# A change to a kernel

A Trainium2 kernel in raw Bass. Each change is traced through the code before it is run; then its result is given, and at the end why.

## The inputs

From the reference program:

~~~python
D_MODEL = 2048
BATCH = 1
SEQ = 128
DEPTH = 1
DEC_BATCH = 1
DEC_SEQ = 512
PAST_LEN = 128
GRID_W = 64
N_MOD = 6
EPS = 1e-6
GLA_HEADS = 4
GLA_DK = D_MODEL // 16
GLA_DV = D_MODEL // 8
GLA_KW = GLA_HEADS * GLA_DK
GLA_VW = GLA_HEADS * GLA_DV
GLA_RANK = 16
GLA_TAU = 16.0
GLA_CHUNK = 64
SWA_HEADS = 16
SWA_KV_HEADS = 4
SWA_GROUP = SWA_HEADS // SWA_KV_HEADS
SWA_HEAD_DIM = 64
SWA_QW = SWA_HEADS * SWA_HEAD_DIM
SWA_KVW = SWA_KV_HEADS * SWA_HEAD_DIM
WINDOW = 128
SWA_BLOCK = 128
ROPE_BASE = 10000.0
N_EXPERTS = 16
EXPERT_FF = D_MODEL // 2
CAPACITY_FACTOR = 2
IN_WIDTHS = (GLA_KW, GLA_KW, GLA_VW, GLA_VW, GLA_RANK, GLA_RANK, SWA_QW, SWA_KVW, SWA_KVW, D_MODEL, D_MODEL)
IN_DIM = 2 * GLA_KW + 2 * GLA_VW + 2 * GLA_RANK + SWA_QW + 2 * SWA_KVW + 2 * D_MODEL
kernel_name = 'hybrid_gla_swa_ec_diffusion_step'
~~~

The reference program's inputs, by name, type and shape:

~~~text
x_prompt: float32 [1, 128, 2048]
x_sample: float32 [1, 512, 2048]
state_gla_fwd: float32 [1, 1, 4, 128, 256]
state_gla_bwd: float32 [1, 1, 4, 128, 256]
cache_k: float32 [1, 1, 128, 4, 64]
cache_v: float32 [1, 1, 128, 4, 64]
c: float32 [1, 2048]
c_ctx: float32 [2048]
w_mod: float32 [1, 2048, 12288]
b_mod: float32 [1, 12288]
g_norm1: float32 [1, 2048]
w_in: float32 [1, 2048, 8736]
w_dec_f: float32 [1, 16, 512]
b_dec_f: float32 [1, 512]
w_dec_b: float32 [1, 16, 512]
b_dec_b: float32 [1, 512]
g_gla: float32 [1, 1024]
attn_sink: float32 [1, 16]
w_branch_a: float32 [1, 1024, 2048]
w_branch_b: float32 [1, 1024, 2048]
w_out: float32 [1, 2048, 2048]
g_norm2: float32 [1, 2048]
w_router: float32 [1, 2048, 16]
w_exp_gate: float32 [1, 16, 2048, 1024]
w_exp_up: float32 [1, 16, 2048, 1024]
w_exp_down: float32 [1, 16, 1024, 2048]
g_final: float32 [2048]
~~~

## The kernel

This version passes the check below. Parts that the changes do not touch are left out, as marked.

~~~python
from contextlib import ExitStack
import numpy as np
import concourse.bass as bass
from concourse import mybir
F32 = mybir.dt.float32
F32R = mybir.dt.float32r
I32 = mybir.dt.int32
U32 = mybir.dt.uint32
ALU = mybir.AluOpType
ACT = mybir.ActivationFunctionType
AX = mybir.AxisListType
ds = bass.ds
P = 128
D = 2048
KT = D // P
LAT, CTX = 512, 128
TOK = LAT + CTX
NT = TOK // P
EPS = 1e-6
BANK = 512
# ... lines 21 to 27 left out
NE, FF = 16, 1024
FT = FF // P
CAP_L = 2 * LAT // NE
CAP_C = 2 * CTX // NE
CAP = CAP_L + CAP_C
# ... lines 33 to 41 left out
SLOT = 2048
# ... lines 43 to 60 left out
EXP_G = 3 * 8
X1_BANKS = (5, 6, 7, 2, 3, 4)
XW = D + 16
PLACE = (0, 3, 1, 4, 2)
ROWS = 3 * 16
ESLOTS = 8
# ... lines 67 to 71 left out
SP = 4
AHEAD = 3
# ... lines 74 to 92 left out
    before = np.where(i[None, :] >= i[:, None], 0.0, -1e30)
    after = np.where(i[None, :] <= i[:, None], 0.0, -1e30)
# ... lines 95 to 113 left out
        self.eng, self.sem, self.base, self.n = eng, sem, 0, 0
    def step(self, ins):
        ins.then_inc(self.sem, 1)
        self.n += 1
        self.eng.wait_ge(self.sem, self.base + self.n)
# ... lines 119 to 126 left out
def build(nc, T):
# ... lines 128 to 137 left out
    x_out = [T["y_sample"][0], T["y_prompt"][0]]
# ... lines 139 to 145 left out
    with ExitStack() as ctx:
        def sb(name, shape, dt=F32):
            return ctx.enter_context(nc.sbuf_tensor(name, shape, dt))
        def sem(name):
            return ctx.enter_context(nc.semaphore(name))
        ps = ctx.enter_context(nc.psum_tensor("ps", [P, 8, BANK], F32))
# ... lines 152 to 167 left out
        gidx = sb("gidx", [CAP, 1], U32)
# ... lines 169 to 172 left out
        def area(at, *dims):
            n = int(np.prod(dims))
            v = ar[:, at:at + n]
            if len(dims) == 2:
                v = v.rearrange("p (a b) -> p a b", a=dims[0])
            if len(dims) == 3:
                v = v.rearrange("p (a b c) -> p a b c", a=dims[0], b=dims[1])
            return v
# ... lines 181 to 185 left out
        junk, junk2 = area(8 * D, D), area(10752, D)
        xrow = area(9 * D, NT, D)
        cond = area(14 * D, P)
# ... lines 189 to 231 left out
        x1 = area(0, NT, D)
        gt1 = area(13312, 2, D)
# ... lines 234 to 236 left out
        arows = cst[:, P:P + D]
# ... lines 238 to 241 left out
        gt2 = area(28240, D)
# ... lines 243 to 253 left out
        flip = cst[0:CAP_L, C_FLIP:C_FLIP + CAP_L]
        vals, idxf = area(26496, CAP), area(26576, CAP)
        idxu = area(26656, CAP).bitcast(U32)
        xs = area(0, XW)
        xsT = split_area("split_xsT", XW, 2, KT, CAP)
        hidT = split_area("split_hidT", XW + 2560, 2, FT, CAP)
        hid = area(XW + 3840, FF)
        ye = area(XW + 4864, D)
        spE = split_area("split_experts", XW + 6912, SP, 2, SLOT)
        exp_slot = [ring[:, 0, :], ring[:, 1, :]] + [hT_area(i * SLOT, SLOT) for i in range(5)] + [area(XW + 6912 + SP * 2 * SLOT, SLOT)]
# ... lines 264 to 270 stand in the diff
        slot_used = sem("slots_used")
        exp_ready = [sem(f"expert_slot_ready{s}") for s in range(ESLOTS)]
        piece_high, piece_ready, piece_used = sem("pieces_high"), sem("pieces_ready"), sem("pieces_used")
        xs_first, up_half = sem("xs_first_transposed"), sem("up_half_product_then_last_banks")
        mT_st, mT_free, mT_ld, xs_h, xs_l, hd_h = (sem("merged_stored"), sem("merged_free"), sem("merged_loaded"),
                                                   sem("xs_high"), sem("xs_low"), sem("hidden_high_then_last_rows_squared"))
        s_condT, s_condS, s_cond0, s_bg, s_eps = (sem("cond_transposed"), sem("cond_silu"), sem("cond_cleared"),
                                                  sem("cond_bias_copied"), sem("eps_set_then_squares_by_dve"))
# ... lines 279 to 310 left out
        n2_sq, n2_h, n2_tr, n2_cp, n2_st, lg_pe = (sem("x1_squares_summed_then_rooted"), sem("xs_normed"), sem("x1_transposed"),
                                                   sem("x1T_copied"), sem("x1_scaled_stored"), sem("logits_by_chunk"))
        af_e, af_r, af_tr, af_cp, tk_d, tk_tr, tk_cp = (sem("aff_exp"), sem("aff_rows"), sem("aff_transposed"),
                                                        sem("aff_copied"), sem("topk"), sem("topk_transposed"), sem("topk_ready"))
        gi_cp, xs_ld, xs_tr = sem("gather_index"), sem("xs_then_last_rows_gathered"), sem("xs_transposed")
        hd_s, hd_r, hd_tr, hd_cp, ye_r, ye_st = (
            sem("gate_silu"), sem("hidden_then_last_rows_summed"), sem("hidden_transposed"), sem("hidden_copied_then_last_squares_summed"),
            sem("expert_out"), sem("expert_added"))
# ... lines 319 to 324 stand in the diff
        def gate_split(sp, n, q, lo, hi):
            first = GATE_PIECES[q][0]
            def mod_sums(k):
                dve = sp.eng
                for r in MOD_ROWS[first + k]:
                    m, kk = r // 4, r % 4
                    part, row, g = m // 4, r % KT, G_GATE + mod_place(m)
# ... lines 332 to 336 left out
                    for who in range(2):
                        acc, c = mod_acc[2 * part + who], cond32[:, row, who:who + 1]
                        if row == 0:
                            dve.tensor_scalar(acc, v, c, None, ALU.mult).then_inc(z_rd, 1)
                        else:
                            dve.wait_ge(z_rd, n * 96 + (2 * GH + 32 * part + 2 * row + who))
                            dve.scalar_tensor_tensor(acc, v, c, acc, ALU.mult, ALU.add).then_inc(z_rd, 1)
# ... lines 344 to 348 left out
        def gate1_rows(dve, i, k):
            for at, place in enumerate(GATE1_AT):
                if place != (i, k):
                    continue
# ... lines 353 to 357 left out
                for who in range(2):
                    acc, c = gate1_acc[block][:, who, :], cond32[:, row, who:who + 1]
                    if row == 0:
                        dve.tensor_scalar(acc, v, c, None, ALU.mult).then_inc(m1_add, 1)
                    else:
                        dve.wait_ge(m1_add, 2 * at + who)
                        dve.scalar_tensor_tensor(acc, v, c, acc, ALU.mult, ALU.add).then_inc(m1_add, 1)
# ... lines 365 to 390 left out
        def copy_pT(act, u):
            for i, _ in enumerate(unit_keys(units[u][0])[1]):
# ... lines 393 to 396 left out
                act.activation(pT_of(u, i), ps[:, turned_bank(n), :], ACT.Copy).then_inc(pt_cp, 1)
        def copy_o(act, u):
            t, g = units[u]
            act.wait_ge(pv_pe, u + 1)
            act.activation(swT[:, 2 * g:2 * g + 2, t * P:(t + 1) * P],
                           ps[:, 6, 0:2 * P].rearrange("p (c q) -> p c q", c=2), ACT.Copy).then_inc(pv_cp, 1)
# ... lines 403 to 406 left out
        hid_parts = parts((0, 2, 0, 4), (4, 3, 0, 4))
        def bank_done(eng, done, before, b, last):
            if b < 4:
                eng.wait_ge(done, before * 4 + (b + 1))
            else:
                eng.wait_ge(piece_used, last + (SP + 1))
        class Split:
            def __init__(self, eng, high):
                self.eng, self.high = eng, high
            def pieces(self, first, turn, granule, gturn, src, lo, hi, beside=None):
                for k in range(lo, hi):
                    s, g = (first + k) % SP, granule(k) if callable(granule) else granule + k // 4
                    raw = ring[:, g % SLOTS, :].rearrange("p (k n) -> p k n", k=4)[:, k % 4, :]
                    if self.high:
                        if k % 4 == 0:
                            self.eng.wait_ge(slot_ready[g % SLOTS], gturn * 16 + 16 * (g // SLOTS + 1))
                        self.eng.wait_ge(piece_used, turn + (first + k + 1))
                        self.eng.activation(spW[:, s, 0, :], raw, ACT.Copy)
                        self.eng.activation(spX[:, s, 0, :], (src[k] if type(src) is dict else src[:, k, :]), ACT.Copy).then_inc(piece_high, 1)
# ... lines 426 to 434 left out
            def first_weights(self, k):
                s, raw = k % SP, first_w[:, k // 4, (k % 4) * BANK:(k % 4 + 1) * BANK]
                if self.high:
                    if k % 4 == 0:
                        self.eng.wait_ge(x_ld[k // 4], 32)
                    self.eng.wait_ge(piece_used, P_A + k + 1)
                    self.eng.activation(spW[:, s, 0, :], raw, ACT.Copy).then_inc(first_high, 1)
# ... lines 442 to 444 left out
            def first_tokens(self, k):
                s = k % SP
                if self.high:
                    self.eng.activation(spX[:, s, 0, :], hT[:, k, :], ACT.Copy).then_inc(piece_high, 1)
# ... lines 449 to 452 left out
            def second_weights(self, k):
                s, raw = k % SP, second_w[k // 4][:, (k % 4) * BANK:(k % 4 + 1) * BANK]
                if self.high:
                    if k % 4 == 0:
                        self.eng.wait_ge(x_ld[k // 4], 48)
                    self.eng.wait_ge(piece_used, P_A + KT + k + 1)
                    self.eng.activation(spW[:, s, 0, :], raw, ACT.Copy).then_inc(first_high, 1)
# ... lines 460 to 462 left out
            def second_tokens(self, k):
                s = k % SP
                if self.high:
                    self.eng.wait_ge(h_m, KT + k + 1)
                    self.eng.activation(spX[:, s, 0, :], hT[:, k, :], ACT.Copy).then_inc(piece_high, 1)
# ... lines 468 to 475 left out
        def _(sync):
# ... lines 477 to 489 left out
            for m in (1, 0):
                for q in range(SECTIONS):
                    for j in range(4):
                        cols = slice(m * D + q * BANK, m * D + (q + 1) * BANK)
# ... lines 494 to 513 left out
            with sync.Fori(0, 4) as n:
                for j in range(12):
# ... lines 516 to 521 left out
                    cols = ds(n * BANK + 5 * D, BANK) if j >= 8 else ds(n * (2 * BANK) + (3 * D + j // 4 * BANK), BANK)
# ... lines 523 to 526 left out
            def expert(e, j):
                sync.wait_ge(piece_ready, e * EXP_G + (P_EXP + j + 1 - ESLOTS))
                sync.sem_inc(loads_issued, 1)
                at, out = ds(e, 1), exp_slot[j % ESLOTS]
                if j < 16:
                    src = (w_eg, w_eu)[j // 8][at, j % 8, :, :, :].squeeze(0)
                    sync.dma_start(k2(out), src).then_inc(exp_ready[j % ESLOTS], 16)
                else:
                    sync.dma_start(out, w_ed[at, :, j - 16, :].squeeze(0)).then_inc(exp_ready[j % ESLOTS], 16)
# ... lines 536 to 538 left out
            sync.wait_ge(piece_used, SP + P_EXP)
# ... lines 540 to 553 left out
        def _(pool):
# ... lines 555 to 558 left out
            def mod_load(dst, who, part, s, n=P):
                pool.dma_start(dst, row_bcast(mod_dram[who, part * D:(part + 1) * D], n)).then_inc(s, 16)
# ... lines 561 to 563 left out
            for who in range(2):
                pool.dma_start(mod_dram[who:who + 1, 2 * D:6 * D], T["b_mod"][0:1, 2 * D:6 * D]).then_inc(mb_ld, 16)
# ... lines 566 to 580 left out
            pool.wait_ge(piece_used, SP + 4 * KT)
# ... lines 582 to 629 left out
            pool.wait_ge(piece_used, SP + P_OUT)
# ... lines 631 to 636 left out
            pool.dma_start(arows[0:2, :], mod_dram[:, 4 * D:5 * D]).then_inc(ar_ld, 16)
            for half in range(4):
                cols = slice(half * BANK, (half + 1) * BANK)
                g = g2_half[0:2, :]
                pool.dma_start(g, row_bcast(T["g_norm2"][0, cols], 2)).then_inc(ar_ld, 16)
                pool.wait_ge(ar_ld, 16 * (half + 2))
                pool.tensor_scalar(arows[0:2, cols], arows[0:2, cols], 1.0, None, ALU.add).then_inc(ar_f, 1)
                pool.wait_ge(ar_f, 2 * half + 1)
                pool.tensor_tensor(arows[0:2, cols], arows[0:2, cols], g, ALU.mult).then_inc(ar_f, 1)
                pool.wait_ge(ar_f, 2 * half + 2)
            pool.dma_start(mod_dram[:, 4 * D:5 * D], arows[0:2, :]).then_inc(ar_st, 16)
# ... lines 648 to 660 left out
            def store_x1(n):
                pool.wait_ge(wo_ev, NT * (n + 1))
                cols = slice(n * BANK, (n + 1) * BANK)
                pool.dma_start(y_dram.rearrange("(t p) d -> p t d", p=P)[:, :, cols], x1[:, :, cols]).then_inc(x1_st, 16)
            def store_scaled(n):
                pool.wait_ge(x1_sc, NT * (n + 1))
                cols = slice(n * BANK, (n + 1) * BANK)
                v = x1[:, :, cols] if n < 3 else xa3
                pool.dma_start(h2_dram.rearrange("(t p) d -> p t d", p=P)[:, :, cols], v).then_inc(n2_st, 16)
# ... lines 670 to 672 left out
            for who in range(2):
                pool.dma_start(shift_rows[KT * who:KT * who + KT, :], mod_dram[who, 3 * D:4 * D].rearrange("(k p) -> k p", p=P))\
# ... lines 675 to 685 left out
            r_out = h2_dram.rearrange("(t p) d -> p t d", p=P)[:, :, D:XW]
# ... lines 687 to 690 left out
            def gather(col):
                pool.tensor_copy(gidx[:, :], col).then_inc(gi_cp, 1)
            def gather_rows():
                pool.indirect_dma_start(xs[0:CAP, :], None, h2_dram, bass.IndirectOffsetOnAxis(ap=gidx[:, :], axis=0))\
# ... lines 695 to 705 left out
            mod_load(gt2[0:CAP_L, :], 0, 5, g2_ld, CAP_L)
            mod_load(gt2[CAP_L:CAP, :], 1, 5, g2_ld, CAP_C)
            pool.wait_ge(slot_used, SLOTS + G_OUT + 16)
            pool.dma_start(gfin, row_bcast(T["g_final"])).then_inc(gf_ld, 16)
            def add_rows(e):
                pool.wait_ge(ye_r, e + 2)
                pool.sem_inc(loads_issued, 1)
                pool.indirect_dma_start(y_dram, bass.IndirectOffsetOnAxis(ap=sidx[:, :], axis=0), ye[0:CAP, :], None,
# ... lines 714 to 737 left out
            gather(idxT[0:CAP, NE:NE + 1])
            pool.wait_ge(gi_cp, NE + 1)
            pool.indirect_dma_start(y_part, None, y_dram, bass.IndirectOffsetOnAxis(ap=sidx[:, :], axis=0)).then_inc(xs_ld, 16)
            for t in range(2, NT):
                pool.wait_ge(piece_ready, (NE - 1) * EXP_G + (P_EXP + 16 + t - 2 + 1))
                load_y(t)
            for t in range(NT):
# ... lines 745 to 755 stand in the diff
            for dr in range(2):
                pool.wait_ge(st_out[dr], 16 * GH)
        @block.tensor
        def _(pe):
            def slot(first, turn):
                s = first % SLOTS
                pe.wait_ge(slot_ready[s], turn * 16 + 16 * (first // SLOTS + 1))
                return ring[:, s, :]
            pe.sem_inc(slot_used, SLOTS)
            pe.sem_inc(piece_used, SP)
# ... lines 766 to 825 left out
            def product(first, turn, n_k, bank_free, done, between=None, first_order=None, lo=0, hi=None):
                for k in range(lo, n_k if hi is None else hi):
# ... lines 828 to 837 left out
                    mm.then_inc(piece_used, 1)
                    if between is not None:
                        between(k)
            def product_T(first, turn, bank_free, done, between=None):
                for k in range(KT):
# ... lines 843 to 859 left out
                    mm.then_inc(piece_used, 1)
# ... lines 861 to 1111 left out
            def mod_sum(n, part, bank_copied=None):
# ... lines 1113 to 1116 left out
                for i in range(4):
                    cols = slice(i % 2 * 2 * P, (i % 2 + 1) * 2 * P)
# ... lines 1119 to 1217 left out
            def turned_rows(i, v):
                pe.transpose(ps[0:CAP_L, 7, i * ROWS:(i + 1) * ROWS], v[0:ROWS, 0:CAP_L], ident[0:ROWS, 0:ROWS]).then_inc(tk_tr, 1)
            def prompt_rows(i, v):
                return pe.matmul(ps[CAP_L:CAP, 7, i * ROWS:(i + 1) * ROWS], v[0:ROWS, 0:CAP_C], ident[0:ROWS, 0:ROWS],
# ... lines 1222 to 1228 left out
            pe.matmul(ps[0:CAP_L, 6, 0:2 * NE], flip, tkT[0:CAP_L, :, NE:2 * NE], start=True, stop=True).then_inc(tk_tr, 1)
            mm = prompt_rows(1, idxf)
            mm = pe.transpose(ps[0:CAP_C, 7, 2 * ROWS:3 * ROWS], idxf[0:ROWS, 0:CAP_C], ident[0:ROWS, 0:ROWS])
            mm.then_inc(tk_tr, 1)
            def xs_transposes(lo, hi, done, bank=0):
                v = xs[0:CAP, 0:D].rearrange("r (g p k) -> r g k p", g=8, k=2)
# ... lines 1235 to 1238 left out
            def hid_transposes(half):
# ... lines 1240 to 1242 left out
                mm.then_inc(hd_tr, 1)
# ... lines 1244 to 1247 left out
            def expert_pe(e, last):
# ... lines 1249 to 1259 left out
                for j in range(16):
                    pe.wait_ge(piece_ready, e * EXP_G + (P_EXP + j + 1))
                    if j < 15:
                        gate_up(j, (0, 1), (0, 1)).then_inc(piece_used, 1)
                    else:
                        gate_up(j, (0,), (0, 1)).then_inc(up_half, 1)
                        gate_up(j, (1,), (0, 1)).then_inc(piece_used, 1)
# ... lines 1267 to 1269 left out
                if not last:
                    pe.wait_ge(n2_h, e + 4)
                    xs_transposes(0, 12, xs_first)
                pe.wait_ge(hd_r, 2 * e + 2)
                hid_transposes(1)
                pe.wait_ge(ye_r, e + 1)
                if last:
                    pe.wait_ge(y_sq, 2)
# ... lines 1278 to 1297 stand in the diff
                expert_pe(e, False)
            expert_pe(NE - 1, True)
        @block.scalar
        def _(act):
            ch = Chain(act, act_step)
            def x_copies(t):
                for q in range(4):
                    act.wait_ge(h_tr, 4 * t + q + 1)
                    act.activation(hT[:, 4 * q:4 * q + 4, t * P:(t + 1) * P],
                                   ps[:, q, :].rearrange("p (k t) -> p k t", k=4), ACT.Copy).then_inc(h_cp, 1)
            def x_square(t):
# ... lines 1309 to 1313 left out
                act.activation(stat[:, NT + t:NT + t + 1], stat[:, t:t + 1], ACT.Sqrt, scale=1.0 / D,
                               bias=epsb[:, :]).then_inc(h_sq, 1)
            def mod_rows(section):
                act.wait_ge(slot_used, SLOTS + 4 * section + 4)
                act.activation(modrow[:, 0, :], ps[:, 7, :], ACT.Copy).then_inc(mr_a, 1)
# ... lines 1319 to 1333 left out
            def gate1_copy(i, bank, lo):
# ... lines 1335 to 1337 left out
                act.activation(modc[:, 0:2 * P], ps[:, bank, lo:lo + 2 * P], ACT.Copy).then_inc(mc_ev, 1)
            def mod_sum(n, part):
                act.wait_ge(s_mT, n * 3 + (13 + part))
                act.wait_ge(mc_st, n * 96 + (128 + 32 * part))
                act.activation(modc[:, 0:2 * P], ps[:, 7, 0:2 * P], ACT.Copy).then_inc(mc_ev, 1)
# ... lines 1343 to 1349 left out
            for i, dst in enumerate((gqT, gkT)):
                if i:
# ... lines 1352 to 1356 left out
                    act.activation(modrow[:, 0, :], ps[:, 7, :], ACT.Copy).then_inc(mr_a, 1)
# ... lines 1358 to 1362 left out
                for b in range(4):
                    bank_done(act, pj_pe, i, b, P_A + KT * i + KT - 1)
                    act.activation(dst[:, b, 0:TA], ps[:, b, 0:TA], ACT.Copy).then_inc(pj_ev, 1)
                bank_done(act, pj_pe, i, 4, P_A + KT * i + KT - 1)
                act.activation(dst[:, :, TA:TOK], ps[:, 4:6, :].rearrange("p b (c t) -> p (b c) t", c=2), ACT.Copy)\
# ... lines 1368 to 1371 left out
            act.activation(gaT[0:n, 0:LAT], ps[0:n, 6, :], ACT.Copy).then_inc(ga_ev, 1)
            act.activation(gaT[0:n, LAT:TOK], ps[0:n, 7, 0:CTX], ACT.Copy).then_inc(ga_ev, 1)
# ... lines 1374 to 1398 left out
            def key_copies(s, part):
# ... lines 1400 to 1403 left out
                act.activation(ks2[s % 2][:, lo:lo + n], ps[:, 4, 0:n], ACT.Copy).then_inc(kt_cp, 1)
# ... lines 1405 to 1409 left out
            for i in range(2):
# ... lines 1411 to 1418 left out
                else:
                    act.wait_ge(piece_used, SP + P_A + KT * 4 - 2)
                    gla_exps(0)
                for b in range(NT):
                    bank_done(act, pj_pe, 2 + i, b, P_A + KT * (2 + i) + KT - 1)
                    act.activation(gv[:, b, i * BANK:(i + 1) * BANK], ps[:, b, :], ACT.Copy).then_inc(pj_ev, 1)
# ... lines 1425 to 1444 left out
            for c in range(3):
                for k in range(AHEAD, KT):
# ... lines 1447 to 1450 left out
                    if c and 0 <= b < NT:
                        act.wait_ge(gr_tr, (c - 1) * NT + b + 1)
                        act.activation(oT[:, 4 * (c - 1):4 * c, b * P:(b + 1) * P],
                                       ps[:, 5 + b % 2, :].rearrange("p (k t) -> p k t", k=4), ACT.Copy).then_inc(gr_cp, 1)
# ... lines 1455 to 1462 left out
            for b in range(NT):
# ... lines 1464 to 1466 left out
                act.activation(kd[:, :, 0, :], kp, ACT.Copy).then_inc(k_dup, 1)
                act.activation(kd[:, :, 1, :], kp, ACT.Copy).then_inc(k_dup, 1)
                if b == NT - 1:
                    act.activation(krow_out, ps[:, b, 0:SKV * HD], ACT.Copy).then_inc(k_dup, 1)
                act.activation(svr[:, b, :], ps[:, b, SKV * HD:2 * SKV * HD], ACT.Copy).then_inc(pj_ev, 1)
            for k in range(AHEAD, KT):
# ... lines 1473 to 1475 left out
                if k >= 6 and k % 3 == 0:
                    g = (k - 6) // 3
                    act.wait_ge(k_tr, g + 1)
                    act.activation(skT[:, g, 0:LAT], ps[:, 6, :], ACT.Copy).then_inc(k_cp, 1)
                    act.activation(skT[:, g, LAT:TOK + P], ps[:, 7, 0:2 * P], ACT.Copy).then_inc(k_cp, 1)
            for i in range(2):
# ... lines 1482 to 1487 left out
                for b in range(4):
                    bank_done(act, pj_pe, 7 + i, b, P_A + KT * (7 + i) + KT - 1)
                    act.activation(swT[:, 4 * i + b, 0:TA], ps[:, b, 0:TA], ACT.Copy).then_inc(pj_ev, 1)
                bank_done(act, pj_pe, 7 + i, 4, P_A + KT * (7 + i) + KT - 1)
                act.activation(swT[:, 4 * i:4 * i + 4, TA:TOK], ps[:, 4:6, :].rearrange("p b (c t) -> p (b c) t", c=2),
                               ACT.Copy).then_inc(pj_ev, 1)
# ... lines 1494 to 1518 left out
            def merged_copy(n, b):
                act.wait_ge(mt_pe, n * NT + (b + 1))
                act.activation(mTc[:, :, b * P:(b + 1) * P],
                               ps[:, 5 + b % 3, :].rearrange("p (k t) -> p k t", k=4), ACT.Copy).then_inc(mt_cp, 1)
# ... lines 1523 to 1578 left out
            for c in range(4):
                to = x1T[c][:, :, TOK:TOK + 2] if c < 3 else kept
                a = act.activation(to, shifts[:, 4 * c:4 * c + 4, :], ACT.Copy)
            ch.step(a)
            act.sem_inc(n2_cp, 1)
            def copy_x1T(c):
                for t in range(NT):
                    i = NT * c + t
                    act.wait_ge(n2_tr, i + 2)
                    act.activation(x1T[c][:, :, t * P:(t + 1) * P],
                                   ps[:, X1_BANKS[i % 6], :].rearrange("p (k t) -> p k t", k=4), ACT.Copy).then_inc(n2_cp, 1)
# ... lines 1590 to 1593 left out
            act.activation(x1T[3][:, :, TOK:TOK + 2], kept[:, :, :], ACT.Copy)
            copy_x1T(3)
            act.wait_ge(n2_sq, 1)
            act.activation(stat[:, NT:2 * NT], stat[:, 0:NT], ACT.Sqrt, scale=1.0 / D, bias=epsb[:, :]).then_inc(n2_sq, 1)
            act.wait_ge(lg_pe, 4)
            act.activation(lgT[:, LAT:TOK + 2], ps[:, 1, 0:CTX + 2], ACT.Copy).then_inc(lg_cp, 1)
            act.wait_ge(lg_pe, 5)
            act.activation(lgT[:, 0:LAT], ps[:, 0, :], ACT.Copy).then_inc(lg_cp, 1)
# ... lines 1602 to 1605 left out
            def copy_xs(lo, hi):
                for dst, src in xs_parts[lo:hi]:
                    a = act.activation(xsT[:, 0, dst:dst + src.shape[1], :], src, ACT.Copy)
                a.then_inc(xs_h, 1)
            def copy_hid(e, half):
                act.wait_ge(hd_tr, 2 * e + (half + 1))
                dst, src = hid_parts[half]
                act.activation(hidT[:, 0, dst:dst + 4, :], src, ACT.Copy).then_inc(hd_h, 1)
            def split_expert(e, lo, hi):
                for j in range(lo, hi):
                    s = j % SP
                    act.wait_ge(exp_ready[j % ESLOTS], e * (16 * EXP_G // ESLOTS) + 16 * (j // ESLOTS + 1))
                    act.wait_ge(piece_used, e * EXP_G + (P_EXP + j + 1))
                    act.activation(spE[:, s, 0, :], exp_slot[j % ESLOTS], ACT.Copy).then_inc(piece_high, 1)
            split_expert(0, 0, AHEAD)
            for i, done in enumerate((tk_tr, xs_first, xs_tr)):
                act.wait_ge(done, 1 if i else 5)
                dst, src = first_xs_parts[i]
                act.activation(xsT[:, 0, dst:dst + src.shape[1], :], src, ACT.Copy).then_inc(xs_h if i else af_cp, 1)
            def y_square(t):
                act.wait_ge(y_ld[t], 16 * GH // 2 + 16 if t < 4 else 16)
                if t < 2:
                    act.wait_ge(ye_r, NE)
                    junk = ps[:, 4:8, :]
                else:
                    act.wait_ge(hd_cp, 2 * NE)
                    junk = ps[:, 0:4, :]
                ch.step(act.activation(junk.rearrange("p b n -> p (b n)"), yrow[t], ACT.Square, accum_out=stat[:, t:t + 1]))
                act.activation(stat[:, NT + t:NT + t + 1], stat[:, t:t + 1], ACT.Sqrt, scale=1.0 / D,
                               bias=epsb[:, :]).then_inc(y_sq, 1)
            def expert_act(e, last):
                split_expert(e, AHEAD, 13)
                act.wait_ge(piece_used, e * EXP_G + (SP + P_EXP + 8))
                act.activation(hid[0:CAP, :], ps[0:CAP, 0:2, :].rearrange("p b n -> p (b n)"), ACT.Silu).then_inc(hd_s, 1)
                if last:
                    split_expert(e, 13, 16)
                    y_square(0)
                    split_expert(e, 16, 17)
                    y_square(1)
                    split_expert(e, 17, 19)
# ... lines 1646 to 1657 stand in the diff
                split_expert(e, 19, 20)
                act.wait_ge(xs_tr, e + 2)
                copy_xs(2, 3)
                split_expert(e, 20, EXP_G)
                split_expert(e + 1, 0, AHEAD)
            with act.Fori(0, NE - 1) as e:
                expert_act(e, False)
            expert_act(NE - 1, True)
            for n in range(4):
                act.wait_ge(hd_r, 2 * NE + n + 1)
                act.activation(ps[0:CAP, n, :], ye[0:CAP, n * BANK:(n + 1) * BANK], ACT.Square,
                               accum_out=part[0:CAP, n, 0:1]).then_inc(hd_h, 1)
            act.wait_ge(hd_cp, 2 * NE + 1)
            act.activation(part[0:CAP, 1, 1:2], part[0:CAP, 0, 1:2], ACT.Sqrt, scale=1.0 / D,
                           bias=epsb[0:CAP, :]).then_inc(hd_h, 1)
        @block.vector
        def _(dve):
# ... lines 1675 to 1687 left out
            for t in range(NT):
                if t + 1 in DVE_SQUARES:
                    dve.wait_ge(x_ld[t + 1], 16)
                    dve.tensor_tensor_reduce(junk2, xrow[:, t + 1, :], xrow[:, t + 1, :], 1.0, 0.0, ALU.mult, ALU.add,
# ... lines 1692 to 1695 left out
                dve.tensor_scalar(xrow[:, t, :], xrow[:, t, :], r, None, ALU.mult).then_inc(h_row, 1)
# ... lines 1697 to 1702 left out
            def scale(section):
                dve.wait_ge(s_mT, section + 1)
                at = slice(KT + 4 * section, KT + 4 * section + 4)
# ... lines 1706 to 1710 left out
                ch.step(dve.scalar_tensor_tensor(v, v, 1.0, gain, ALU.add, ALU.mult))
            def shift(section):
# ... lines 1713 to 1715 left out
                at = slice(4 * section, 4 * section + 4)
# ... lines 1717 to 1720 left out
            def scale_tokens(k):
                for who, v in enumerate((hT[:, k, 0:LAT], hT[:, k, LAT:TOK])):
                    a = dve.tensor_scalar(v, v, modT[:, KT + k, who:who + 1], None, ALU.mult)
# ... lines 1724 to 1793 left out
            def gla_scaled(s):
# ... lines 1795 to 1802 left out
                dve.scalar_tensor_tensor(xq, gqT[:, h, :], float(GK) ** -0.5, xq, ALU.mult, ALU.mult).then_inc(g_m, 1)
# ... lines 1804 to 1819 left out
            def state_chain(s, lo, hi):
# ... lines 1821 to 1824 left out
                for u in range(lo, hi):
# ... lines 1826 to 1839 left out
                    dve.scalar_tensor_tensor(st[:, dr, dst, :], before, decay[:, s % 4, c:c + 1], U,
                                             ALU.mult, ALU.add).then_inc(s_up, 1)
# ... lines 1842 to 1870 left out
            def gated_row(c, b):
# ... lines 1872 to 1881 left out
                dve.tensor_tensor(o, o, sil[:, b, :], ALU.mult).then_inc(gr_o, 1)
# ... lines 1883 to 1958 left out
            def gates_dve(n, last):
# ... lines 1960 to 1962 left out
                for b in range(NT):
                    bank_done(dve, gt_pe, n * 4 + 1, b, n * 48 + (P_GATE + sum(GATE_PIECES[1]) - 1))
                    dve.wait_ge(gt_act, n * 10 + (b + 1))
                    dve.tensor_tensor(mrow[:, b, :], ps[:, b, :], sg[:, b, :], ALU.mult).then_inc(gt_dve, 1)
# ... lines 1967 to 1973 left out
                for b in range(NT):
                    bank_done(dve, gt_pe, n * 4 + 3, b, n * 48 + (P_GATE + sum(GATE_PIECES[3]) - 1))
                    dve.wait_ge(gt_act, n * 10 + (NT + b + 1))
                    dve.tensor_tensor(mtmp[b], ps[:, b, :], sg[:, b, :], ALU.mult).then_inc(dve2_step, 1)
# ... lines 1978 to 1983 left out
            def scale_x1(n, b):
                cols, who = slice(n * BANK, (n + 1) * BANK), b // 4
                to = x1[:, b, cols] if n < 3 else xa3[:, b, :]
                dve.tensor_tensor(to, x1[:, b, cols], A2c[n % 2][:, who, :], ALU.mult).then_inc(x1_sc, 1)
            for n in range(4):
# ... lines 1989 to 2002 left out
                for b in range(NT):
                    bank_done(dve, wo_pe, n, b, n * KT + (P_OUT + KT - 1))
                    dve.tensor_tensor(wtmp[:, b, :], ps[:, b, :], gt1[:, b // 4, n * BANK:(n + 1) * BANK], ALU.mult).then_inc(wo_rd, 1)
# ... lines 2006 to 2016 left out
            for t in range(NT):
                v = x1[:, t, 3 * BANK:]
                dve.tensor_tensor_reduce(modc[:, :], v, v, 1.0, 0.0, ALU.mult, ALU.add, part[:, 3, PLACE[t]:PLACE[t] + 1]).then_inc(sq_part, 1)
# ... lines 2020 to 2029 left out
            ch.step(dve.tensor_tensor(a0, lg, r.unsqueeze(2).to_broadcast([P, NT, NE]), ALU.mult))
# ... lines 2031 to 2038 left out
            dve.tensor_tensor(a0, a0, a1[:, :, 2:3].to_broadcast([P, NT, NE]), ALU.mult).then_inc(af_r, 1)
# ... lines 2040 to 2043 left out
            for r in range(CAP_L // 8):
                v = vals[0:ROWS, 8 * r:8 * r + 8]
                if r < CAP_L // 8 - 1:
# ... lines 2047 to 2051 left out
                ch.step(dve.match_replace(a, v, a, -1.0) if r < CAP_L // 8 - 1 else found)
            dve.tensor_scalar(idxf[0:ROWS, 0:CAP_L], idxu[0:ROWS, 0:CAP_L], cst[0:ROWS, C_FROM:C_FROM + 1], None, ALU.add)\
               .then_inc(tk_d, 1)
            dve.wait_ge(tk_tr, 2)
            dve.tensor_copy(tkT[0:CAP_L], ps[0:CAP_L, 7, 0:2 * ROWS].rearrange("p (v c) -> p v c", v=2)).then_inc(tk_d, 1)
            dve.wait_ge(tk_d, 3)
            dve.wait_ge(tk_tr, 3)
            first, turned = tkT[0:CAP_L, :, 0:NE], ps[0:CAP_L, 6, 0:2 * NE].rearrange("p (v c) -> p v c", v=2)
            ch.step(dve.tensor_tensor(tkD[0:CAP_L], first, turned, ALU.subtract))
            ch.step(dve.scalar_tensor_tensor(tkI[0:CAP_L, :], tkD[0:CAP_L, 0, :], 0.0, tkD[0:CAP_L, 1, :], ALU.is_ge, ALU.mult))
            ch.step(dve.tensor_tensor(tkI[0:CAP_L, :], tkI[0:CAP_L, :], turned[:, 1, :], ALU.add))
            dve.tensor_copy(gidx[0:CAP_L, :], tkI[0:CAP_L, 0:1])
            dve.wait_ge(tk_tr, 4)
            dve.tensor_copy(gidx[CAP_L:CAP, :], ps[CAP_L:CAP, 7, 5 * NE:5 * NE + 1]).then_inc(gi_cp, 1)
            ch.step(dve.tensor_copy(tkT[CAP_L:CAP], ps[CAP_L:CAP, 7, 0:2 * ROWS].rearrange("p (v c) -> p v c", v=2)))
            dve.tensor_copy(idxT[0:CAP_L, 0:NE], tkI[0:CAP_L, 0:NE])
            dve.tensor_copy(idxT[CAP_L:CAP, 0:NE], tkT[CAP_L:CAP, 1, 2 * NE:]).then_inc(tk_cp, 1)
            ch.step(dve.tensor_scalar(tkP[0:CAP_C, :], ps[0:CAP_C, 7, 2 * ROWS + ROWS - 1:3 * ROWS], -float(LAT), None, ALU.add))
            dve.memset(idxT[:, NE:NE + 1], 0).then_inc(tk_cp, 1)
            dve.wait_ge(tk_cp, 2)
            dve.tensor_copy(idxT[0:CAP_C, NE:NE + 1], tkP[0:CAP_C, :]).then_inc(tk_cp, 1)
            dve.tensor_tensor(gateT[0:CAP_L, :], first[:, 0, :], turned[:, 0, :], ALU.max)
            dve.tensor_copy(gateT[CAP_L:CAP, :], tkT[CAP_L:CAP, 0, 2 * NE:]).then_inc(tk_cp, 1)
# ... lines 2075 to 2080 left out
            def hid_product(half):
                cols = slice(half * BANK, (half + 1) * BANK)
                dve.tensor_tensor(hid[0:CAP, cols], hid[0:CAP, cols], ps[0:CAP, 2 + half, :], ALU.mult).then_inc(hd_r, 1)
            def low_hid(e, half):
                dve.wait_ge(hd_h, 2 * e + (half + 1))
                dst, src = hid_parts[half]
                dve.tensor_tensor(hidT[:, 1, dst:dst + 4, :], src, hidT[:, 0, dst:dst + 4, :].bitcast(F32),
                                  ALU.subtract).then_inc(hd_cp, 1)
            def low_expert(e, lo, hi):
                for j in range(lo, hi):
                    s = j % SP
                    dve.wait_ge(piece_high, e * EXP_G + (P_EXP + j + 1))
                    dve.tensor_tensor(spE[:, s, 1, :], exp_slot[j % ESLOTS], spE[:, s, 0, :].bitcast(F32), ALU.subtract)\
                       .then_inc(piece_ready, 1)
            def norm_xs(lo, hi):
                v = xs[0:CAP, lo:hi]
                dve.scalar_tensor_tensor(v, v, xs[0:CAP, D:D + 1], arows[0:CAP, lo:hi], ALU.mult, ALU.add).then_inc(n2_h, 1)
            dve.wait_ge(br_ld, 64)
            dve.wait_ge(ga_is, 1)
            low_expert(0, 0, 2)
# ... lines 2101 to 2103 left out
            norm_xs(1536, D)
            dve.wait_ge(af_cp, 2)
            low_xs(first_xs_parts[:1]).then_inc(xs_l, 1)
            low_expert(0, 2, AHEAD)
            dve.wait_ge(xs_h, 2)
            low_xs(first_xs_parts[1:])
            def y_scale(t):
                dve.wait_ge(gf_ld, 16)
                dve.wait_ge(y_sq, t + 1)
                r = stat[:, NT + t:NT + t + 1]
# ... lines 2114 to 2122 stand in the diff
                dve.wait_ge(piece_used, e * EXP_G + (SP + P_EXP + 16))
                hid_product(1)
# ... lines 2125 to 2138 stand in the diff
                    cols = slice(n * BANK, (n + 1) * BANK)
                    dve.wait_ge(ye_r, NE + n + 1)
                    dve.tensor_tensor(ye[0:CAP, cols], ye[0:CAP, cols], y_part[:, cols], ALU.add).then_inc(hd_r, 1)
                for n in range(4):
                    cols = slice(n * BANK, (n + 1) * BANK)
                    dve.wait_ge(up_half, NE + n + 1)
                    dve.scalar_tensor_tensor(ye[0:CAP, cols], ps[0:CAP, 4 + n, :], gateT[0:CAP, e:e + 1], gt2[0:CAP, cols],
                                             ALU.mult, ALU.mult).then_inc(ye_r, 1)
                    if n:
# ... lines 2148 to 2166 stand in the diff
                norm_xs(0, D)
                low_expert(e, 10, 18)
                dve.wait_ge(hd_s, e + 1)
                dve.wait_ge(up_half, e + 1)
                hid_product(0)
                dve.wait_ge(piece_used, e * EXP_G + (SP + P_EXP + 16))
                hid_product(1)
                low_hid(e, 0)
                low_expert(e, 18, 19)
# ... lines 2176 to 2178 left out
                low_expert(e, 19, 20)
                dve.wait_ge(xs_h, 2 * e + 4)
                low_xs(xs_parts[2:]).then_inc(xs_l, 1)
                low_expert(e, 20, EXP_G)
                low_expert(e + 1, 0, AHEAD)
                dve.wait_ge(piece_used, e * EXP_G + (SP + P_EXP + EXP_G))
                dve.wait_ge(g2_ld, 32)
                dve.wait_ge(ye_free, e + 1)
                dve.scalar_tensor_tensor(ye[0:CAP, :], ps[0:CAP, 4:8, :].rearrange("p b n -> p (b n)"),
                                         gateT[0:CAP, ds(e, 1)], gt2[0:CAP, :], ALU.mult, ALU.mult).then_inc(ye_r, 1)
# ... lines 2189 to 2194 left out
OUTS = [("y_prompt", (1, CTX, D)), ("y_sample", (1, LAT, D)), ("ns_fwd", (1, 1, GH, GK, GV)),
        ("ns_bwd", (1, 1, GH, GK, GV)), ("nk", (1, 1, CTX, SKV, HD)), ("nv", (1, 1, CTX, SKV, HD))]
def kernel(**inputs):
# ... lines 2198 to 2202 left out
    T = {name: nc.dram_tensor(name, a.shape, F32, kind="ExternalInput").ap() for name, a in arrays.items()}
    for name, shape in OUTS:
        T[name] = nc.dram_tensor(name, shape, F32, kind="ExternalOutput").ap()
# ... lines 2206 to 2208 left out
~~~

## The check

Each version is built for the chip and then run in the instruction-level simulator with its race detector on. The run must end, and the outputs must be finite and agree with the reference within bounds. A version can fail by a data race, a semaphore race, a deadlock, NaN or inf, wrong values, a read of memory that it has not written, or a refusal by the build. The simulator fills memory that was never written with NaN and refuses most reads of bytes that still belong to an earlier tile. The race detector takes semaphore waits and drains, with what follows from them, as order. Queue order serves between TensorE's matmuls and transposes, except in the row-tile case below; on another engine it does not order a compute instruction's write after an earlier compute instruction's read, whatever the distance. It also counts as data races, when nothing orders them, two engines on one PSUM bank and 32-partition quadrant, reads included; two matmuls from different row tiles of one tiling mode into one bank and quadrant; and two Pool instructions in which different Q7 cores both read or both write the same 16 partitions, the cores being counted from each operand's start partition. A wait on an engine's compute instruction covers its earlier compute instructions. Most reads of SBUF or PSUM bytes last written under another tensor's name are refused, padding included.

## Change 1, to the kernel above

~~~diff
--- before.py
+++ after.py
@@ -264,7 +264,9 @@
         gfin = ring[:, 2, :]
         yrow = [area(0, D), arows, exp_slot[0], exp_slot[1], exp_slot[2]]
         y_part = ring[0:CAP, 3, :]
-        last_rows, last_prompt = area(XW, D), area(XW + 6912, D)
+        last_rows = area(XW, D)
+        PLAIN = 2
+        hid_whole = area(XW + D, PLAIN * CAP).rearrange("p (k c) -> p k c", k=PLAIN)
         tkP = area(27712, 1)
         s_cst = sem("consts_loaded")
         slot_ready = [sem(f"slot_ready{s}") for s in range(SLOTS)]
@@ -319,6 +321,7 @@
         y_ld, y_sq, y_r = [sem(f"states_then_y_loaded{t}") for t in range(NT)], sem("y_rooted"), sem("y_ready")
         st_ld = [y_ld[0:2], y_ld[2:4]]
         gf_ld, y_sto = sem("gfinal_loaded"), sem("y_out")
+        hd_w = sem("hidden_whole_copied")
         act_step, dve_step, dve2_step, pool_step = sem("act_step"), sem("dve_step"), sem("dve_loop_step"), sem("pool_step")
         loads_issued = sem("loads_issued")
         ye_free, x1_st = sem("ye_free"), sem("x1_stored")
@@ -745,11 +748,10 @@
                 pool.wait_ge(y_r, t + 1)
                 pool.dma_start(y_of[t], yrow[t]).then_inc(y_sto, 16)
             pool.wait_ge(y_sto, 16 * NT)
-            pool.wait_ge(y_r, NT + 1)
+            pool.wait_ge(y_r, NT + 2)
             pool.indirect_dma_start(x_out[0], bass.IndirectOffsetOnAxis(ap=sidx[0:CAP_L, :], axis=0), last_rows[0:CAP_L, :], None)\
                 .then_inc(y_sto, 16)
-            pool.wait_ge(y_r, NT + 2)
-            pool.indirect_dma_start(x_out[1], bass.IndirectOffsetOnAxis(ap=gidx[0:CAP_C, :], axis=0), last_prompt[0:CAP_C, :],
+            pool.indirect_dma_start(x_out[1], bass.IndirectOffsetOnAxis(ap=gidx[0:CAP_C, :], axis=0), last_rows[CAP_L:CAP, :],
                                     None).then_inc(y_sto, 16)
             pool.wait_ge(y_sto, 16 * (NT + 2))
             pool.wait_ge(kv_st, 32)
@@ -1278,20 +1280,26 @@
                 def down(k, n, x, w):
                     return pe.matmul(ps[0:CAP, 4 + n, :], hidT[:, x, k, :], spE[:, (16 + k) % SP, w, n * BANK:(n + 1) * BANK],
                                      start=(k == 0 and x == w), stop=(k == FT - 1 and x == 1))
+                def down_plain(k):
+                    j = 16 + k
+                    pe.wait_ge(exp_ready[j % ESLOTS], e * (16 * EXP_G // ESLOTS) + 16 * (j // ESLOTS + 1))
+                    for n in range(4):
+                        mm = pe.matmul(ps[0:CAP, 4 + n, :], hid_whole[:, k - (FT - PLAIN), :],
+                                       exp_slot[j % ESLOTS][:, n * BANK:(n + 1) * BANK], start=False, stop=k == FT - 1)
+                        if k == FT - 1:
+                            mm.then_inc(up_half, 1)
                 for k in range(FT):
+                    if last and k >= FT - PLAIN:
+                        pe.wait_ge(hd_w, 1)
+                        down_plain(k)
+                        continue
                     pe.wait_ge(piece_ready, e * EXP_G + (P_EXP + 16 + k + 1))
                     if k % 4 == 0:
                         pe.wait_ge(hd_cp, 2 * e + (k // 4 + 1))
-                    if last and k == FT - 1:
+                    for x, w in ((0, 0), (0, 1), (1, 0)):
                         for n in range(4):
-                            for x, w in ((0, 0), (0, 1), (1, 0)):
-                                mm = down(k, n, x, w)
-                            mm.then_inc(up_half, 1)
-                    else:
-                        for x, w in ((0, 0), (0, 1), (1, 0)):
-                            for n in range(4):
-                                mm = down(k, n, x, w)
-                        mm.then_inc(piece_used, 1)
+                            mm = down(k, n, x, w)
+                    mm.then_inc(piece_used, 1)
                     if k == 0 and not last:
                         xs_transposes(12, KT, xs_tr)
             with pe.Fori(0, NE - 1) as e:
@@ -1646,12 +1654,16 @@
                 else:
                     split_expert(e, 13, 19)
                 copy_hid(e, 0)
+                if last:
+                    act.wait_ge(hd_tr, 2 * e + 2)
+                    act.activation(hid_whole, hid_parts[1][1][:, 4 - PLAIN:4, :], ACT.Copy).then_inc(hd_w, 1)
                 copy_hid(e, 1)
                 if last:
                     split_expert(e, 19, 21)
-                    for t in range(2, NT):
-                        y_square(t)
-                        split_expert(e, 19 + t, 20 + t)
+                    y_square(2)
+                    split_expert(e, 21, EXP_G - PLAIN)
+                    y_square(3)
+                    y_square(4)
                     return
                 act.wait_ge(xs_first, e + 2)
                 copy_xs(0, 2)
@@ -2114,9 +2126,7 @@
                 ch.step(dve.reciprocal(r, r))
                 dve.scalar_tensor_tensor(yrow[t], yrow[t], r, gfin, ALU.mult, ALU.mult).then_inc(y_r, 1)
             def last_expert_dve(e):
-                low_expert(e, AHEAD, 17)
-                y_scale(0)
-                low_expert(e, 17, 18)
+                low_expert(e, AHEAD, 18)
                 dve.wait_ge(hd_s, e + 1)
                 dve.wait_ge(up_half, e + 1)
                 hid_product(0)
@@ -2125,14 +2135,12 @@
                 low_hid(e, 0)
                 low_expert(e, 18, 19)
                 low_hid(e, 1)
-                low_expert(e, 19, 20)
+                y_scale(0)
+                low_expert(e, 19, 21)
                 y_scale(1)
+                low_expert(e, 21, EXP_G - PLAIN)
                 for t in range(2, NT):
-                    low_expert(e, 18 + t, 19 + t)
-                    if t > 2:
-                        y_scale(t - 1)
-                low_expert(e, 23, EXP_G)
-                y_scale(NT - 1)
+                    y_scale(t)
                 dve.wait_ge(ye_free, e + 1)
                 dve.wait_ge(xs_ld, 16 * (NE + 1))
                 def add_part(n):
@@ -2148,19 +2156,17 @@
                         add_part(n - 1)
                 add_part(3)
                 dve.wait_ge(hd_r, 2 * NE + 4)
-                for n in range(2):
-                    cols = slice(2 * n * BANK, 2 * (n + 1) * BANK)
-                    a = dve.tensor_tensor(last_rows[0:CAP, cols], ye[0:CAP, cols], gfin[0:CAP, cols], ALU.mult)
-                ch.step(a)
+                lo, hi = slice(0, 2 * BANK), slice(2 * BANK, D)
+                ch.step(dve.tensor_tensor(last_rows[0:CAP, hi], ye[0:CAP, hi], gfin[0:CAP, hi], ALU.mult))
                 dve.wait_ge(hd_h, 2 * NE + 4)
                 dve.tensor_reduce(part[0:CAP, 0, 1:2], part[0:CAP, :, 0:1].rearrange("p c t -> p t c"), AX.X, ALU.add)\
                    .then_inc(hd_cp, 1)
                 dve.wait_ge(hd_h, 2 * NE + 5)
                 r = part[0:CAP, 1, 1:2]
                 ch.step(dve.reciprocal(r, r))
-                v = last_rows[0:CAP_L, :]
-                dve.tensor_scalar(v, v, r[0:CAP_L, :], None, ALU.mult).then_inc(y_r, 1)
-                dve.tensor_scalar(last_prompt[0:CAP_C, :], last_rows[CAP_L:CAP, :], r[CAP_L:CAP, :], None, ALU.mult).then_inc(y_r, 1)
+                dve.tensor_scalar(last_rows[0:CAP, hi], last_rows[0:CAP, hi], r, None, ALU.mult).then_inc(y_r, 1)
+                dve.scalar_tensor_tensor(last_rows[0:CAP, lo], ye[0:CAP, lo], r, gfin[0:CAP, lo], ALU.mult, ALU.mult)\
+                   .then_inc(y_r, 1)
             def expert_dve(e):
                 low_expert(e, AHEAD, 10)
                 dve.wait_ge(xs_ld, e * 16 + 32)
~~~

### Trace

1. The hunks in order.
- H1: drops `last_prompt`; adds `PLAIN = 2` and `hid_whole = area(XW + D, 160)`, words 4112..4271 of `ar`, shape [128, 2, 80], plain fp32.
- H2: new semaphore `hd_w`.
- H3: Pool waits `y_r >= NT + 2` once; the prompt scatter now reads `last_rows[64:80]` with offsets `gidx[0:16]`.
- H4: TensorE, last expert, k = 6, 7 run `down_plain`: `hid_whole` times raw `exp_slot[6]`, `exp_slot[7]` into banks 4..7; `up_half` rises on k = 7.
- H5: ScalarE copies `hid_parts[1][1][:, 2:4, :]` into `hid_whole`, raising `hd_w`.
- H6: last `split_expert` calls end at j = 21; `y_square(2..4)` regrouped.
- H7, H8: VectorE moves `y_scale(0..4)`; `low_expert` ends at j = 21.
- H9: `last_rows` is written in halves `hi` and `lo` over 80 partitions; two `y_r` increments.

2. Who owns the bytes of `hid_whole`? XW = 2064, so `last_rows` is 2064..4111 and `hid_whole` 4112..4271. `xsT` starts at 2064 and `hidT` at XW + 2560 = 4624, so `xsT` spans 2 × 16 × 80 = 2560 words, 2064..4623. `hid_whole` lies inside `xsT`, in its low half (2064 + 1280 = 3344 onward), at offset 768, tiles k = 9..11.

3. Is the new ScalarE write ordered after the readers of `xsT`? The readers are the `gate_up` matmuls of expert 15. The copy waits `hd_tr >= 2*15 + 2 = 32`, raised by `hid_transposes(1)`, which TensorE issues after all the `gate_up` calls. A wait on a compute instruction covers that engine's earlier compute instructions. For the last expert no `low_xs` or `copy_xs` follows, since `expert_act` returns early and `last_expert_dve` does not call `low_xs`. The wait on `hd_tr` closes this.

4. Is the read of `hid_whole` a read under another name? `xsT` comes from `split_area("split_xsT", ...)`, a separate name, while `hid_whole` is a view of `ar`. ScalarE writes all 128 × 160 words through `ar`, and `pe.wait_ge(hd_w, 1)` precedes both `down_plain` calls, which read [:, 0, :] and [:, 1, :]. Every byte read was written first under the same name. `last_rows` ends at 4111 and does not overlap.

5. PSUM source of the copy. `hid_parts = parts((0, 2, 0, 4), (4, 3, 0, 4))`; the body of `parts` is left out. `copy_hid` writes `hidT[:, 0, dst:dst + 4, :]` from `src`, so `src` is [128, 4, 80] with dst = 4, and [:, 2:4, :] holds k = 6, 7, matching `k - (FT - PLAIN)` = 0, 1. Can another engine touch that bank meanwhile? VectorE `low_hid(15, 1)` waits `hd_h >= 32`, raised by `copy_hid(15, 1)`, issued after the new copy, so that wait covers it. `low_hid(15, 0)` waits only `hd_h >= 31` but reads the other part, which by the tuples is bank 2 against bank 3. `hid_product(1)` read bank 3 earlier and is covered through `hd_r >= 32` and then `hd_tr`. `y_square(2)` writes banks 0..3 after `hd_cp >= 32`, which follows `hd_h >= 32`.

6. Raw weights in `down_plain`. The wait is `exp_ready[j % 8] >= e*48 + 16*(j//8 + 1)`: for e = 15, j = 22 it is slot 6 at 768, for j = 23 slot 7 at 768, the values `split_expert` used. The loads wait `piece_ready >= 360 + P_EXP + 15` and `+ 16`, met by `low_expert(15, 3, 18)`, which read the old contents (j = 14, 15). Nothing refills slots 6 and 7 later; `yrow` uses slots 0..2 only.

7. Operand types. Both operands are fp32 views; lhsT [128, 80], rhs [128, 512], output `ps[0:80, 4+n, :]`, one bank. The Trainium skill, page "TensorE: Matmul & The Clock Gate", allows a 128×512 moving operand for all dtypes. The printed `pe.matmul(..., flip, tkT[...])` is fp32 as well. The group starts at k = 0, x = w = 0 with `start=True`; `down_plain` uses `start=False` and accumulates, `stop` at k = 7. A full fp32 product is no less exact than the three split terms.

8. Counts. For e = 15 `piece_ready` now ends at 360 + P_EXP + 22. Pool's `load_y(t)` waits are +17, +18, +19; TensorE's highest is k = 5, +22. `piece_used` rose for k = 0..6 before and now for k = 0..5; `split_expert` j = 21 needs +22, met after 18 pieces given the SP = 4 head start. `up_half` reaches 16 after `gate_up`, then 17..20 in `down_plain(7)`; VectorE waits NE + n + 1 = 17..20. The counts agree.

9. Does the new order form a cycle? ScalarE runs `y_square(0)` and `y_square(1)` before `split_expert(17, 19)`; TensorE waits `y_sq >= 2` before the down loop. VectorE `y_scale(0)` and `y_scale(1)` need those and the load of `gfin` (`gf_ld`). `y_square(2)` needs `hd_cp >= 32` from `low_hid(15, 1)`, ahead of `y_scale(0)`, and `y_ld[2]`, loaded after piece +17. `split_expert` j = 21 follows, needing k = 1 done, which needs `piece_ready` +18, long met. `low_expert(21, 22)` then feeds k = 5. `y_square(3)`, `y_square(4)` depend on loads at +18, +19. No wait points forward to itself.

10. `last_rows` writes. They overlay `xsT`; VectorE has waited `up_half >= 20`, covering all TensorE reads. The `hi` write follows `hd_r >= 36` and is chained by `ch.step`. The `lo` write reads `ye` (covered by `hd_r >= 36`), `r` (chained reciprocal) and `gfin` (`gf_ld`). All inputs start at partition 0. Values are ye × r × gfin in both halves. ScalarE's Squares also read `ye`, a read beside a read in SBUF. `y_r` reaches 5 from `y_scale`, then 7; Pool waits 7 before both scatters.

11. The prompt scatter. Data rows sit on partitions 64..79, offsets on `gidx[0:16]`; before the change both started at partition 0, which is why `last_prompt` existed. The offsets are written by `gather(idxT[0:CAP, NE:NE + 1])` and covered by `gi_cp >= 17`. Row i of the source pairs with offset i by position in the patterns. Is a different start partition legal? On whether offsets must share the data's partitions the Trainium skill does not say. The other scatter reads `last_rows[0:64]` and writes a different DRAM tensor, so the two DMAs share no bytes they write.

12. Weighing. No printed line shows an unordered access, a miscounted wait or an unwritten read. The riskiest new access is the `hid_whole` write over `xsT`, closed by `act.wait_ge(hd_tr, 2 * e + 2)` and, for its reader, `pe.wait_ge(hd_w, 1)`. Open points are the scatter with data at partition 64 and the unseen `split_area` and `parts`; neither yields a fault from the printed code. The version is expected to pass.

Verdict before the run: it passes the check (chance of passing: 70 in 100).

### Result

The version passed the check.

## Why change 1 passed

A near version failed with a data race:

~~~text
PsumBankConflict: PSUM bank conflict (core 0): DVE READ(ps) and the earlier Activation READ(ps) both use PSUM bank 3, partitions 0-31, and nothing orders them: the earlier instruction is Activation instruction #1785 and engine DVE is only synchronized with Activation instructions through #1784.
Prior Instruction I-11802 : ACT Activation out=[dt.float32@ar_set+4112:[[30288, 128], [1, 160]]] in=[dt.float32@ps_set+1696:[[4096, 128], [1, 160]], 0, 1, 0] func=ActivationFunctionType.Copy  update:S[hidden_whole_copied]++1
[cut]
~~~

From that version to this one:

~~~diff
--- before.py
+++ after.py
@@ -1655,7 +1655,9 @@
                     split_expert(e, 13, 19)
                 copy_hid(e, 0)
+                if last:
+                    act.wait_ge(hd_tr, 2 * e + 2)
+                    act.activation(hid_whole, hid_parts[1][1][:, 4 - PLAIN:4, :], ACT.Copy).then_inc(hd_w, 1)
                 copy_hid(e, 1)
                 if last:
-                    act.activation(hid_whole, hid_parts[1][1][:, 4 - PLAIN:4, :], ACT.Copy).then_inc(hd_w, 1)
                     split_expert(e, 19, 21)
                     y_square(2)
~~~

The tightest place is the new ScalarE copy into `hid_whole`, which reads `hid_parts[1][1][:, 4 - PLAIN:4, :]` out of PSUM bank 3. VectorE reads the same bank in `low_hid(e, 1)`, and its guard there is `dve.wait_ge(hd_h, 2 * e + (half + 1))`, 32 for e = 15, raised by `copy_hid(e, 1)`.

A wait on an engine's compute instruction covers its earlier compute instructions, not later ones. The passing version issues the copy before `copy_hid(e, 1)`, so the wait covers it. Because the copy now comes first, it needs its own `act.wait_ge(hd_tr, 2 * e + 2)`, also 32, before reading the transposes.

The near version issued the copy directly after `copy_hid(e, 1)`. The message matches: the earlier read is Activation #1785, raising `hidden_whole_copied` and writing `ar_set+4112`, while DVE is synchronized only through #1784. Its input offset 1696 is 3 × 512 + 2 × 80, in bank 3. The DVE reader is likely `low_hid(e, 1)`; the message is cut.

The rule comes from the message and from the Trainium skill, page "PSUM — Partial Sum Buffer": two engines on one bank and quadrant collide, reads against reads included. Neither version was run on a chip.

The trace in hindsight. Step 5 decided it: it found that `low_hid(15, 1)` waits `hd_h >= 32`, raised after the new copy. 

Step 5 took banks 2 and 3 from the tuples of the left-out `parts`; the message confirms bank 3. Steps 2 and 4 rested on the left-out `split_area`; the message confirms the offset 4112. Step 7's remark that the `flip` matmul is fp32 rested on unprinted types. Step 11 left open the scatter with data on partitions 64..79 and offsets on `gidx[0:CAP_C, :]`; the build and the simulator accept it, and on a chip it is not run.

To carry over. When a change adds a second ScalarE read of a PSUM bank that VectorE also reads, check that it is issued no later than the instruction whose semaphore VectorE waits on, or that another wait orders the two reads. If it moves ahead of the helper that held the wait on the producer, check that it carries that wait itself.
